# A change to a kernel

A Trainium2 kernel in raw Bass. Each change is traced through the code before it is run; then its result is given, and at the end why.

## The inputs

From the reference program:

~~~python
D_MODEL = 1024
BATCH = 1
SEQ = 256
DEPTH = 2
HEAD_DIM = 64
MIX_WIDTH = D_MODEL
FOX_HEADS = MIX_WIDTH // (4 * HEAD_DIM)
MOBA_HEADS = MIX_WIDTH // (4 * HEAD_DIM)
RWKV_HEADS = MIX_WIDTH // (2 * HEAD_DIM)
FOX_WIDTH = FOX_HEADS * HEAD_DIM
MOBA_WIDTH = MOBA_HEADS * HEAD_DIM
RWKV_WIDTH = RWKV_HEADS * HEAD_DIM
RWKV_DECAY_LORA = 64
RWKV_ICLR_LORA = 64
RWKV_GATE_LORA = 160
RWKV_GN_EPS = 64e-5
FOX_IN = 3 * FOX_WIDTH + FOX_HEADS
MOBA_IN = 3 * MOBA_WIDTH
RWKV_IN = 3 * RWKV_WIDTH + RWKV_DECAY_LORA + RWKV_ICLR_LORA + RWKV_GATE_LORA
IN_WIDTH = FOX_IN + MOBA_IN + RWKV_IN
FOX_QBLOCK = 128
MOBA_BLOCK = 256
MOBA_TOPK = 3
MOBA_QCHUNK = 32
ROPE_THETA = 500000.0
ROPE_DIM = HEAD_DIM // 4
FFN_DIM = 2816
MEM_LEN = 256
XATTN_HEADS = 4
XATTN_HEAD_DIM = 128
XATTN_WIDTH = XATTN_HEADS * XATTN_HEAD_DIM
NORM_EPS = 1e-6
CONV_WIDTH = 512
CONV_KSIZE = 3
ATTN_HEADS = 8
ATTN_WIDTH = ATTN_HEADS * HEAD_DIM
IDX_HEADS = 8
IDX_DIM = 64
INDEX_TOPK = 256
Q_BLOCK = 128
def setup_inputs(seed=0):
    out = dict(first_inputs(seed))
    for name, value in second_inputs(seed + 1).items():
        if name != "x":
            out[name + "_2"] = value
    return out
def setup_inputs(seed=0):
    import zlib
    import numpy as np
    out = dict(_drawn_inputs(seed))
    spreads = {}
    factors = {'ffn1_norm': 2.978,
     'fox_q_gain': 8.0,
     'fox_k_gain': 8.0,
     'moba_q_gain': 8.0,
     'moba_k_gain': 8.0,
     'rwkv_k_k': 4.614,
     'rwkv_ln_w': 4.202,
     'rwkv_ln_b': 3.519,
     'xattn_norm': 8.0,
     'xattn_mem_norm': 8.0,
     'xattn_q_gain': 8.0,
     'xattn_k_gain': 8.0,
     'ffn2_norm': 3.615,
     'q_norm_g_2': 29.268,
     'k_norm_g_2': 32.713,
     'norm_g_2': 2.811,
     'pool_scale_2': 8.0}
    for name, (base, spread) in spreads.items():
        noise = np.random.default_rng([zlib.crc32(name.encode()), seed]).standard_normal(out[name].shape)
        drawn = base * np.exp(spread * noise) if base else spread * noise
        out[name] = __import__('jax').numpy.asarray(drawn.astype(out[name].dtype))
    for name, factor in factors.items():
        out[name] = (out[name] * factor).astype(out[name].dtype)
    return out
~~~

## The kernel

This version passes the check below. Parts that the changes do not touch are left out, as marked.

~~~python
import numpy as np
import concourse.bass as bass
from concourse import mybir
F32 = mybir.dt.float32
F32R = mybir.dt.float32r
BF16 = mybir.dt.bfloat16
I32 = mybir.dt.int32
ACT = mybir.ActivationFunctionType
ALU = mybir.AluOpType
AX = mybir.AxisListType.X
P = 128
S = 256
NT = S // P
D = 1024
DEPTH = 2
FFN = 2816
NJ = FFN // 256
# ... lines 18 to 22 left out
UNITS_FFN = 6 * NJ
# ... lines 24 to 33 left out
PV_FFN1, PV_MIX, PV_X, PV_MEM, PV_FFN2, PV_XQ, PV_XK = 0, 8, 16, 24, 32, 40, 41
PV_MUL, PV_MUK, PV_MUR, PV_MUV, PV_KA, PV_KK, PV_RK, PV_A0, PV_N = 42, 45, 49, 53, 57, 61, 65, 69, 73
PV_XG = PV_N + 19
PV_OML, PV_OMK, PV_OMR, PV_OMV, PV_OMA = (PV_N + i for i in (0, 3, 7, 11, 15))
R_LW, R_LB, R_GQ, R_GK, R_FB, R_N = 0, 512, 1024, 1536, 2048, 2052
PW_NORM, PW_CONV, PW_PS, PW_N = 0, 8, 20, 24
Q_GQ, Q_GK, Q_N = 0, 512, 1024
# ... lines 41 to 83 left out
    def mark(self, ins, *what):
        self.n += 1
        if self.known:
            assert self.values[what] == self.n, what
        else:
            assert what not in self.values, what
            self.values[what] = self.n
        ins.then_inc(self.sem, 1)
# ... lines 92 to 97 left out
           "tile_done", "silu", "h_ready", "h_turned", "ht_hi", "ht_lo", "x_done", "z_act", "z_dve", "z_act1",
# ... lines 99 to 101 left out
class Program:
# ... lines 103 to 105 left out
        self.split_hi, self.split_lo, self.unit_used = s["split_hi"], s["split_lo"], s["unit_used"]
        self.turned, self.turned_hi, self.turned_lo = s["turned"], s["turned_hi"], s["turned_lo"]
        self.squares, self.mean_square, self.rstd = s["squares"], s["mean_square"], s["rstd"]
        self.tile_done = s["tile_done"]
        self.silu, self.h_ready, self.h_turned = s["silu"], s["h_ready"], s["h_turned"]
        self.ht_hi, self.ht_lo, self.x_done = s["ht_hi"], s["ht_lo"], s["x_done"]
# ... lines 112 to 121 left out
        self.s_start, self.s_tables, self.s_out = dma("loaded_start"), dma("loaded_tables"), dma("stored")
        self.d_par, self.d_rows, self.d_lora, self.d_mem = dma("d_par"), dma("d_rows"), dma("d_lora"), dma("d_mem")
        self.d_par2, self.d_rows2, self.d_lora2, self.d_band = (dma("d_par2"), dma("d_rows2"), dma("d_lora2"),
                                                                dma("d_band"))
# ... lines 126 to 130 left out
        self.X = sb("x_res", [P, NT, D], F32)
        self.AHI, self.ALO = sb("a_hi", [P, 8, S], F32R), sb("a_lo", [P, 8, S], F32R)
        self.HHI, self.HLO = sb("h_hi", [P, 2, S], F32R), sb("h_lo", [P, 2, S], F32R)
# ... lines 134 to 139 left out
        self.PS = nc.alloc_psum_tensor("ps", [P, 8 * 512], F32)
        self.places1()
        self.places2()
    def bank(self, b, n=512, nb=1):
        return self.PS[:, b * 512:b * 512 + (n if nb == 1 else nb * 512)]
    def c(self, name):
        o, n = COFF[name]
        return self.C[:, o:o + n]
# ... lines 148 to 158 left out
        self.XN, hsg = self.mem(NT, D), self.mem(2, NT, 256)
        self.H, self.SG = hsg[:, 0], hsg[:, 1]
        xn = self.XN.rearrange("p a b -> p (a b)")
        self.rows, self.LORA, self.PV, self.Z = self.mem(R_N), self.mem(3, 512), self.mem(96), self.mem(NT, ZN)
# ... lines 163 to 203 left out
        both = self.MEM.rearrange("p t d -> p (t d)")
# ... lines 205 to 216 left out
        self.slot = {n: self.mem(NT, 512) for n in SLOTS}
        self.ikw = self.mem(NT, 72)
        self.mg = [[self.mem(NT, 512) for h in range(2)] for branch in range(3)]
        self.rows2, self.PW, self.pv2 = self.mem(Q_N), self.mem(4, P), self.mem(PW_N)
# ... lines 221 to 256 left out
    def act_split(self, n=1):
        act = self.nc.scalar
        for _ in range(n):
            u, self.n_hi = self.n_hi, self.n_hi + 1
            if u >= UNITS:
                return
            if u >= RING:
                act.wait_ge(*self.unit_used(u - RING))
            act.wait_ge(self.s_load[u % RING], 16 * (u // RING + 1))
            self.split_hi.mark(act.activation(self.weights(self.whi, u), self.weights(self.raw, u), ACT.Copy), u)
    def dve_split(self, n=1):
        dve = self.nc.vector
        for _ in range(n):
            u, self.n_lo = self.n_lo, self.n_lo + 1
            if u >= UNITS:
                return
# ... lines 273 to 284 stand in the diff
            w = out.shape[1]
            a_h, a_l = ahi[:, kt, t * P:(t + 1) * P], alo[:, kt, t * P:(t + 1) * P]
            hi, lo = self.whi[i][:, kk, 0:w], self.wlo[i][:, kk, 0:w]
            pe.matmul(out, a_h, hi, start=start, stop=False, skip_group_check=True)
            pe.matmul(out, a_h, lo, start=False, stop=False, skip_group_check=True)
            last = pe.matmul(out, a_l, hi, start=False, stop=True, skip_group_check=True)
            if midway is not None and n == len(jobs) // 2 - 1:
                self.tile_done.mark(last, *midway)
        self.unit_used.mark(last, u)
        return u
    def pe_unit_turned(self, n, blocks, beside=()):
# ... lines 296 to 299 left out
        for kk in range(2):
            kt = 2 * n + kk
            for out, c, w, first, t in beside:
                hi, lo = self.whi[i][:, kk, c:c + w], self.wlo[i][:, kk, c:c + w]
# ... lines 304 to 307 left out
            for out, c, w, first in blocks:
                hi, lo = self.whi[i][:, kk, c:c + w], self.wlo[i][:, kk, c:c + w]
                pe.matmul(out, hi, self.AHI[:, kt, :], start=first and kt == 0, stop=False, skip_group_check=True)
# ... lines 311 to 319 stand in the diff
                                 for kk in range(2) for t in range(NT)], self.AHI, self.ALO,
                                late if u == 0 else ())
        return last
    def pe_turn(self, key, cols, banks, ready, kt0=0):
        pe = self.nc.tensor
        for k, src in enumerate(cols):
            pe.wait_ge(*ready[k * len(ready) // len(cols)])
            if k >= len(banks):
                pe.wait_ge(*self.turned_lo(key, kt0 + k - len(banks)))
# ... lines 329 to 334 stand in the diff
            act.wait_ge(*self.turned(key, kt0 + k))
            self.turned_hi.mark(act.activation(self.AHI[:, kt0 + k, :], self.bank(banks[k % len(banks)], S), ACT.Copy,
                                               scale=gain[:, k:k + 1] if gain is not None else 1.0), key, kt0 + k)
    def dve_turn(self, key, n, banks, gain=None, kt0=0):
        dve = self.nc.vector
        for k in range(n):
            ps, hi = self.bank(banks[k % len(banks)], S), self.AHI[:, kt0 + k, :].bitcast(F32)
            dve.wait_ge(*self.turned_hi(key, kt0 + k))
            if gain is None:
                ins = dve.tensor_tensor(self.ALO[:, kt0 + k, :], ps, hi, ALU.subtract)
            else:
                ins = dve.scalar_tensor_tensor(self.ALO[:, kt0 + k, :], ps, gain[:, k:k + 1], hi, ALU.mult,
                                               ALU.subtract)
            self.turned_lo.mark(ins, key, kt0 + k)
    def tiles(self, src, n=8, skip=0):
        return [[src[:, t, skip + k * P:skip + (k + 1) * P] for t in range(NT)] for k in range(n)]
    def rs(self, slot, t=None):
        o = 72 + 4 * slot
        return self.SM[:, o:o + NT] if t is None else self.SM[:, o + t:o + t + 1]
    def act_squares(self, key, src, junk, slot=0):
        act = self.nc.scalar
        o = 74 + 4 * slot
        for t in range(NT):
            act.wait_ge(*self.squares.last())
            self.squares.mark(act.activation(junk[t], src[:, t, :], ACT.Square,
                                             accum_out=self.SM[:, o + t:o + t + 1]), key, t)
    def dve_rstd(self, key, slot=0):
        dve = self.nc.vector
        o = 74 + 4 * slot
        dve.wait_ge(*self.squares(key, NT - 1))
        self.mean_square.mark(dve.tensor_scalar(self.rs(slot), self.SM[:, o:o + NT], 1.0 / D, EPS, ALU.mult, ALU.add),
                              key)
    def pool_rstd(self, key, slot=0):
# ... lines 368 to 371 left out
    def dve_add_half(self, l, what, h, banks, scale, unit, by_tile=False):
        dve = self.nc.vector
        if not by_tile:
            dve.wait_ge(*self.unit_used(unit))
        for t in range(NT):
            x = self.X[:, t, h * 512:(h + 1) * 512]
            if by_tile:
                dve.wait_ge(*(self.unit_used(unit) if t else self.tile_done(l, what, h)))
            ins = dve.scalar_tensor_tensor(x, self.bank(banks[t]), scale, x, ALU.mult, ALU.add)
# ... lines 381 to 465 stand in the diff
            pe.wait_ge(sem, value)
        self.pe_gemm(banks, 8, width=width, key=key, late=late)
    def act_cols(self, blk, l, g, unit, dst, col, bank, width=512, func=ACT.Copy):
        act = self.nc.scalar
        act.wait_ge(*self.unit_used(unit))
        self.z_act.mark(act.activation(dst[:, 0, col:col + width], self.bank(bank, width), func, scale=self.rs(0, 0)),
                        blk, l, g)
    def act_cols1(self, blk, l, g, unit, dst, col, bank, width=512, func=ACT.Copy):
        act = self.nc.scalar
        act.wait_ge(*self.unit_used(unit))
        self.z_act1.mark(act.activation(dst[:, 1, col:col + width], self.bank(bank, width), func, scale=self.rs(0, 1)),
                         blk, l, g)
    def dve_cols(self, blk, l, g, unit, dst, col, bank, width=512):
        dve = self.nc.vector
        dve.wait_ge(*self.unit_used(unit))
        self.z_dve.mark(dve.tensor_scalar(dst[:, 1, col:col + width], self.bank(bank, width), self.rs(0, 1), None,
                                          ALU.mult), blk, l, g)
    def dve_head_norm(self, key, x, nh, hd, tmp, sm, m, gain=None):
# ... lines 484 to 490 left out
    def dve_head_scale(self, key, x, nh, hd, sm, m, pooled, gain=None):
# ... lines 492 to 520 left out
    def act_turn_plain(self, key, dst, n, b, turned, m, gain=1.0):
# ... lines 522 to 580 left out
    def act_mix_squares(self, l):
# ... lines 582 to 589 stand in the diff
        dve, x = self.nc.vector, self.rs(0)
        dve.wait_ge(*self.squares(("mix", l), 1, 1))
        self.mean_square.mark(dve.tensor_tensor(x, self.part[:, 0:2], self.part[:, 2:4], ALU.add), ("mix", l), "sum")
        dve.wait_ge(*self.mean_square(("mix", l), "sum"))
        self.mean_square.mark(dve.tensor_scalar(x, x, 1.0 / D, EPS, ALU.mult, ALU.add), ("mix", l))
        dve.wait_ge(*self.rstd(("mix", l)))
        for t in range(NT):
            self.diag.mark(dve.tensor_scalar(self.DG[:, t, :], self.c("ident"), self.rs(0, t), None, ALU.mult), l, t)
    def pe_mix_turn(self, l):
        pe, banks = self.nc.tensor, (4, 5, 6, 7)
        for k in range(8):
            pe.wait_ge(*(self.turned_lo(("mix", l), k - 4) if k >= 4 else self.diag(l, 1)))
# ... lines 602 to 852 left out
    def dve_rw_inv0(self, l):
        dve, m = self.nc.vector, self.rw_dve
        for t, g in self.GROUPS4:
            T = self.T2[t][g]
# ... lines 857 to 860 left out
        for t, g in self.GROUPS4:
            T, eye = self.T2[t][g], self.c("ident64").unsqueeze(1).to_broadcast([P, 8, HD])
            T = T.rearrange("p a h c -> p (a h) c")
            dve.wait_ge(*m("TI 0", l, t, g))
            m.mark(dve.tensor_tensor(T, T, eye, ALU.add), "T", l, t, g, 0)
    def pe_rw_level(self, l, lv):
# ... lines 867 to 875 left out
        for t, g in self.GROUPS4:
            T, X = self.T2[t][g], self.XG[t][g]
# ... lines 878 to 887 left out
    def dve_rw_level(self, l, lv):
# ... lines 889 to 891 left out
            m.mark(dve.tensor_tensor(self.XG[t][g], self.x4(t, g), self.b4(f"low{lv}"), ALU.mult), "X", l, t, g, lv)
        for t, g in self.GROUPS4:
            n = 2 if lv < 5 else 1
            T = self.T2[t][g][:, 0:n].rearrange("p a h c -> p (a h c)")
# ... lines 896 to 906 left out
        first = t == 0 and c == 0
# ... lines 908 to 985 left out
        ps = self.bank(6, 256).rearrange("p (h d) -> p h d", h=4)
# ... lines 987 to 1093 left out
        gain = R_GQ if q else R_GK
# ... lines 1095 to 1171 left out
        m.mark(act.activation(ab, ab, ACT.Exp, scale=-1.0), "exp", l)
        act.wait_ge(*m.last())
        m.mark(act.activation(ab, ab, ACT.Ln, bias=1.0), "log", l)
# ... lines 1175 to 1195 left out
        pe, key = self.nc.tensor, self.akey(l, fox, qt)
        nk, qs = P * (qt + 1), slice(qt * P, (qt + 1) * P)
# ... lines 1198 to 1214 left out
        dve, m, key, SB = self.nc.vector, self.at_dve, self.akey(l, fox, qt), self.aSB[fox, qt]
        nk, scale = P * (qt + 1), float(HD) ** -0.5
# ... lines 1217 to 1227 left out
        key = self.akey(l, fox, qt)
# ... lines 1229 to 1235 left out
        key = self.akey(l, fox, qt)
# ... lines 1237 to 1240 left out
        before = {(True, 0): self.rw_act("exp before", l, 1), (True, 1): self.rw_dve("kk", l, 3),
                  (False, 0): self.at_dve(("fox", l, 1), "out")}
# ... lines 1243 to 1338 left out
    def pe_xa_values(self, l, i):
# ... lines 1340 to 1344 left out
        for n in range(2):
            h = 2 * hp + n
            for k in range(NT):
                ins = pe.matmul(self.bank(hp)[:, n * S + t * P:n * S + (t + 1) * P], self.kV[:, k, h * P:(h + 1) * P],
# ... lines 1349 to 1367 stand in the diff
        self.pe_xa_scores(l, 2)
        self.pe_xa_length(l, 1)
# ... lines 1370 to 1375 left out
        self.pe_xo(l, 0, 0)
        self.pe_xa_probs(l, 3)
        self.pe_xa_values(l, 2)
# ... lines 1379 to 1385 stand in the diff
        for n in range(2):
            o = 2 * i + n
            self.xa_act.mark(act.activation(self.xP[i][:, n, :], self.bank(4 + i)[:, n * S:(n + 1) * S], ACT.Exp,
                                            scale=self.xrq[:, o:o + 1], bias=self.xmx[:, o:o + 1],
# ... lines 1390 to 1394 left out
    def act_xo(self, l, hp):
        act = self.nc.scalar
        act.wait_ge(*self.xa_pe("values", l, 2 * hp + 1))
        self.turned_hi.mark(act.activation(self.AHI[:, 2 * hp:2 * hp + 2, :],
# ... lines 1399 to 1407 stand in the diff
        act.wait_ge(*self.xa_dve("q", l))
# ... lines 1409 to 1417 left out
        self.act_xa_moved(l, 3)
# ... lines 1419 to 1424 stand in the diff
        dve.wait_ge(*self.xa_pe("length", l, hp))
# ... lines 1426 to 1445 left out
    def dve_xo(self, l, hp):
        dve = self.nc.vector
        dve.wait_ge(*self.turned_hi(("xo", l), hp))
        self.turned_lo.mark(dve.tensor_tensor(self.ALO[:, 2 * hp:2 * hp + 2, :],
                                              self.bank(hp).rearrange("p (k s) -> p k s", k=2),
# ... lines 1451 to 1460 stand in the diff
        self.dve_xa_length(l, 0)
# ... lines 1462 to 1473 left out
        self.dve_split(2)
# ... lines 1475 to 1480 stand in the diff
        for hp in range(2):
# ... lines 1482 to 1484 left out
    def unit(self, l, stage):
        first = {"ffn1": 0, "z": 66, "kv": 94, "wo_a": 102, "wo_b": 106, "xq": 110, "xo": 114, "ffn2": 118}
        return l * UNITS1 + first[stage]
    def unit2(self, l, stage):
        first = {"p": 0, "outs": 69, "w_o": 81}
# ... lines 1490 to 1496 left out
        pe, banks = self.nc.tensor, self.ZB[g]
# ... lines 1498 to 1531 left out
    def pe_mix(self, l):
# ... lines 1533 to 1630 left out
        for h in range(2):
            self.pe_wo_a(l, h, 0)
# ... lines 1633 to 1640 stand in the diff
        self.act_turn(("mix", l), 8, (4, 5, 6, 7), self.PV[:, PV_MIX:PV_MIX + 8])
# ... lines 1642 to 1720 left out
        self.act_turn(("wo_a", l), 2, (2, 3), kt0=2)
        self.act_rw_norm(l, 1)
# ... lines 1723 to 1728 stand in the diff
        self.dve_turn(("mix", l), 8, (4, 5, 6, 7), self.PV[:, PV_MIX:PV_MIX + 8])
# ... lines 1730 to 1824 left out
        self.dve_turn(("wo_b", l), 4, (4, 5, 6, 7), kt0=4)
        self.dve_split(3)
# ... lines 1827 to 1832 stand in the diff
        self.pool_rstd(("mix", l))
# ... lines 1834 to 1849 left out
    def group(self, name):
        g = self.GROUPS.index(name)
        first = 4 * g - 3 * (g > 1)
        dst = self.ikw if name == "ik" else self.slot[name] if name in self.slot else self.mg[name[2]][name[1]]
        return self.unit2(self.layer, "p") + first, ((2 * g) % 3, (2 * g + 1) % 3), dst
    def pe_group(self, l, name, n):
        pe, g = self.nc.tensor, self.GROUPS.index(name)
        self.layer = l
        unit, banks, dst = self.group(name)
        assert self.n_pe == unit + n
        late = []
        if n == 0:
            if g > 1:
                pe.wait_ge(*self.z_act1("p", l, self.GROUPS[g - 2]))
            if g > 0:
                late = [self.z_act("p", l, self.GROUPS[g - 1])]
        if g == 0:
            pe.wait_ge(*self.turned_lo(("p2", l), 2 * n + 1))
        if name == "ik":
            self.pe_unit_keys(banks, late)
            return
        self.pe_unit([(self.bank(banks[t]), kk, 2 * n + kk, t, n == 0 and kk == 0) for t in range(NT)
                      for kk in range(2)], self.AHI, self.ALO, late, 2)
    def pe_unit_keys(self, banks, late):
# ... lines 1874 to 1876 left out
        hi, lo = self.weights(self.whi, u), self.weights(self.wlo, u)
        for t in range(NT):
            if t:
                for sem, value in late:
# ... lines 1881 to 1889 left out
    def act_group(self, l, name):
        act = self.nc.scalar
        self.layer = l
        unit, banks, dst = self.group(name)
# ... lines 1894 to 1966 left out
        gain = self.rows2[:, Q_GK:Q_GK + 512] if name == "k" else self.rows2[:, Q_GQ:Q_GQ + 512]
# ... lines 1968 to 1985 left out
        nk, first = P * (qt + 1), HD * (h % 2)
        bank, slot = (4 + h % 2, h // 2) if qt == 0 else (4 + 2 * (h // 4) + h % 2, (h // 2) % 2)
# ... lines 1988 to 1990 left out
        nk, qs = P * (qt + 1), slice(qt * P, (qt + 1) * P)
# ... lines 1992 to 2006 left out
        nk = P * (qt + 1)
# ... lines 2008 to 2014 left out
        for n, (ps, sb) in enumerate(self.sp_banks(qt)):
# ... lines 2016 to 2030 left out
        dve, m, nk = self.nc.vector, self.sp_dve, P * (qt + 1)
# ... lines 2032 to 2047 left out
        for n, (ps, sb) in enumerate(self.sp_banks(qt)):
# ... lines 2049 to 2088 left out
        for half in range(2):
# ... lines 2090 to 2097 left out
        act, (hi, lo) = self.nc.scalar, self.place(name, half)
# ... lines 2099 to 2109 left out
        dve, (hi, lo) = self.nc.vector, self.place(name, half)
# ... lines 2111 to 2195 left out
        act, (hi, lo) = self.nc.scalar, self.place("conv", half)
# ... lines 2197 to 2201 left out
        dve, (hi, lo) = self.nc.vector, self.place("conv", half)
# ... lines 2203 to 2213 left out
        pe, banks = self.nc.tensor, self.OUT_BANKS[name, h]
# ... lines 2215 to 2222 left out
        hi, lo = self.place(name, half)
# ... lines 2224 to 2226 left out
        banks, g, x = self.OUT_BANKS[name, h], self.mg[self.MG[name]][h], self.mg[0][h]
# ... lines 2228 to 2265 left out
    def pe_wo(self, l, h, half, n):
        pe = self.nc.tensor
        i = 2 * half + n
        pe.wait_ge(*self.turned_lo(("w_o", l), i))
        if i == 0:
            pe.wait_ge(*(self.turned_lo(("w_o", l), 1) if h == 0 else self.merge("gated", l, 0, "attn", 1)))
        self.pe_unit([(self.bank(4 + 2 * h + t), kk, 2 * i + kk, t, i == 0 and kk == 0) for t in range(NT)
                      for kk in range(2)], self.AHI, self.ALO,
                     midway=(l, "out", h) if l == DEPTH - 1 and h == 1 and i == 3 else None)
    def x_banks(self, l):
        return (4, 5, 2, 3) if l else (4, 5, 6, 7)
# ... lines 2277 to 2285 stand in the diff
        self.pe_sp_index(l)
        self.pe_group(l, "k", 3)
# ... lines 2288 to 2346 left out
        for half in range(2):
# ... lines 2348 to 2357 left out
        self.pe_wo_turn(l, 1)
# ... lines 2359 to 2371 stand in the diff
        self.act_group(l, "ik")
        self.act_split(3)
# ... lines 2374 to 2443 left out
        if l + 1 < DEPTH:
            self.act_load2(l + 1)
# ... lines 2446 to 2457 stand in the diff
        self.dve_split(5)
# ... lines 2459 to 2549 left out
        self.dve_split(3)
# ... lines 2551 to 2556 stand in the diff
    def pool_block2(self, l):
        self.pool_rstd(("p2", l))
        for name in ("k", "q"):
            self.pool_sp_norm(l, name)
    def act_load1(self, l):
        act, a = self.nc.scalar, self.a
        if l:
            act.wait_ge(*self.x_done(l - 1, "xa", 1))
            act.wait_ge(*self.turned_lo(("ffn2", l - 1), 7))
        act.dma_start(self.PV[:, 0:PV_N], a["pv1"][l]).then_inc(self.d_par, 16)
    def act_load_rows(self, l):
        act, a = self.nc.scalar, self.a
        act.dma_start(self.LORA, a["lora"][l].rearrange("k p n -> p k n")).then_inc(self.d_lora, 16)
        if l:
            act.wait_ge(*self.x_done(l - 1, "xa", 1))
# ... lines 2572 to 2581 left out
    def act_load2(self, l):
# ... lines 2583 to 2587 left out
        else:
            act.wait_ge(*self.x_done(DEPTH - 1, "xa", 1))
            act.wait_ge(*self.turned_lo(("ffn2", DEPTH - 1), 7))
        act.dma_start(self.pv2[:, 0:PW_N], a["pv2"][l]).then_inc(self.d_par2, 16)
        act.dma_start(self.rows2, a["rows2"][l].to_broadcast([P, Q_N])).then_inc(self.d_rows2, 16)
        act.dma_start(self.PW, a["poolw"][l].rearrange("g p n -> p g n")).then_inc(self.d_lora2, 16)
    def pe_program(self):
# ... lines 2595 to 2604 stand in the diff
        act, a, n = self.nc.scalar, self.a, COFF["ident"][1]
        act.dma_start(self.C[:, 0:n], a["consts"][:, 0:n]).then_inc(self.s_start, 16)
        self.act_load1(0)
        act.dma_start(self.X[:, 1, :], a["x"].rearrange("(t p) d -> p t d", p=P)[:, 1, :]).then_inc(self.s_start, 16)
        act.wait_ge(*self.cleared("all"))
        self.act_split(1)
        for l in range(DEPTH):
            act.wait_ge(self.d_par, 16 * (l + 1))
# ... lines 2613 to 2662 left out
def units(w):
    k, n = w.shape
    pad = -n % 512
    if pad:
        w = np.concatenate([w, np.zeros((k, pad), w.dtype)], 1)
    return w.reshape(k // 256, 2, P, (n + pad) // 512, 512).transpose(3, 0, 2, 1, 4).reshape(-1, P, 1024)
def ffn_units(w_in, w_out):
# ... lines 2670 to 2679 stand in the diff
    n = {k: np.asarray(v) for k, v in inputs.items()}
    seq, pv1, rows1, lora, pv2, rows2, poolw = [], [], [], [], [], [], []
    for l in range(DEPTH):
# ... lines 2683 to 2746 left out
~~~

## The check

Each version is built for the chip and then run in the instruction-level simulator with its race detector on. The run must end, and the outputs must be finite and agree with the reference within bounds. A version can fail by a data race, a semaphore race, a deadlock, NaN or inf, wrong values, a read of memory that it has not written, or a refusal by the build. The simulator fills memory that was never written with NaN and refuses most reads of bytes that still belong to an earlier tile.

## Change 1, to the kernel above

~~~diff
--- before.py
+++ after.py
@@ -273,12 +273,14 @@
             dve.wait_ge(*self.split_hi(u))
             self.split_lo.mark(dve.tensor_tensor(self.weights(self.wlo, u), self.weights(self.raw, u),
                                                  self.weights(self.whi, u).bitcast(F32), ALU.subtract), u)
-    def pe_unit(self, jobs, ahi, alo, late=(), late_at=1, midway=None):
+    def pe_unit(self, jobs, ahi, alo, late=(), late_at=1, midway=None, between=None):
         pe = self.nc.tensor
         u, self.n_pe = self.n_pe, self.n_pe + 1
         i = u % RING
         pe.wait_ge(*self.split_lo(u))
         for n, (out, kk, kt, t, start) in enumerate(jobs):
+            if between is not None and n == len(jobs) - 1:
+                between()
             if n == late_at:
                 for sem, value in late:
                     pe.wait_ge(sem, value)
@@ -311,9 +313,9 @@
                 pe.matmul(out, hi, self.ALO[:, kt, :], start=False, stop=False, skip_group_check=True)
                 last = pe.matmul(out, lo, self.AHI[:, kt, :], start=False, stop=True, skip_group_check=True)
         self.unit_used.mark(last, u)
-    def pe_gemm(self, banks, nk, kt0=0, width=512, key=None, first=True, late=()):
-        pe = self.nc.tensor
-        for u in range(nk // 2):
+    def pe_gemm(self, banks, nk, kt0=0, width=512, key=None, first=True, late=(), units=None):
+        pe = self.nc.tensor
+        for u in range(nk // 2) if units is None else units:
             if key is not None:
                 pe.wait_ge(*self.turned_lo(key, kt0 + 2 * u + 1))
             last = self.pe_unit([(self.bank(banks[t], width), kk, kt0 + 2 * u + kk, t, first and u == 0 and kk == 0)
@@ -329,6 +331,48 @@
             for t in range(NT):
                 ins = pe.transpose(self.bank(banks[k % len(banks)])[:, t * P:(t + 1) * P], src[t], self.c("ident"))
             self.turned.mark(ins, key, kt0 + k)
+    TURN_BANKS = {"ffn1": (6, 7, 0, 2), "xa": (4, 5, 6, 7), "ffn2": (0, 1, 2, 3)}
+    def pe_turn_x(self, key, banks, ready, k0, n):
+        pe = self.nc.tensor
+        pe.wait_ge(*ready)
+        for k in range(k0, k0 + n):
+            for t in range(NT):
+                ins = pe.transpose(self.bank(banks[k % 4])[:, t * P:(t + 1) * P], self.X[:, t, k * P:(k + 1) * P],
+                                   self.c("ident"))
+            self.turned.mark(ins, key, k)
+    def act_turn_x(self, key, banks, gain, k0, n, slot=0):
+        act = self.nc.scalar
+        for k in range(k0, k0 + n):
+            act.wait_ge(*self.turned(key, k))
+            self.turned_hi.mark(act.activation(self.AHI[:, (k + slot) % 8, :], self.bank(banks[k % 4], S), ACT.Copy,
+                                               scale=gain[:, k:k + 1]), key, k)
+    def dve_turn_x(self, key, banks, gain, k0, n, slot=0):
+        dve = self.nc.vector
+        for k in range(k0, k0 + n):
+            place = (k + slot) % 8
+            dve.wait_ge(*self.turned_hi(key, k))
+            self.turned_lo.mark(dve.scalar_tensor_tensor(self.ALO[:, place, :], self.bank(banks[k % 4], S),
+                                                         gain[:, k:k + 1], self.AHI[:, place, :].bitcast(F32), ALU.mult,
+                                                         ALU.subtract), key, k)
+    def early(self, stage, l):
+        if stage == "p2":
+            return ("p2", l), self.x_banks(l), self.pv2[:, PW_NORM:PW_NORM + 8], (self.d_par2, 16 * (l + 1)), 0
+        o = {"ffn1": PV_FFN1, "xa": PV_X, "ffn2": PV_FFN2}[stage]
+        return ((stage, l), self.TURN_BANKS[stage], self.PV[:, o:o + 8], (self.d_par, 16 * (l + 1)),
+                4 if stage == "ffn2" else 0)
+    def pe_early(self, stage, l, ready):
+        key, banks, gain, loaded, slot = self.early(stage, l)
+        self.pe_turn_x(key, banks, ready, 0, 4)
+    def act_early_turn(self, stage, l):
+        key, banks, gain, loaded, slot = self.early(stage, l)
+        self.nc.scalar.wait_ge(*loaded)
+        self.act_turn_x(key, banks, gain, 0, 4, slot)
+    def dve_early_turn(self, stage, l):
+        key, banks, gain, loaded, slot = self.early(stage, l)
+        self.nc.vector.wait_ge(*loaded)
+        self.dve_turn_x(key, banks, gain, 0, 4, slot)
+    def after_ffn(self, l, f):
+        return None if f == "ffn1" else ("ffn1", l + 1) if l + 1 < DEPTH else ("p2", 0)
     def act_turn(self, key, n, banks, gain=None, kt0=0):
         act = self.nc.scalar
         for k in range(n):
@@ -381,85 +425,152 @@
             if by_tile and t == 0:
                 self.x_done.mark(ins, l, what, h, "first tile")
         self.x_done.mark(ins, l, what, h)
-    FFN_TURN = {"ffn1": (6, 7, 0, 1, 2, 3), "ffn2": (0, 1, 2, 3, 6, 7)}
     def pe_ffn(self, l, f, ready):
         pe = self.nc.tensor
-        key = (f, l)
-        self.pe_turn(key, self.tiles(self.X), self.FFN_TURN[f], [ready[0]] * 3 + [ready[1]] * 5)
-        for j in range(NJ):
-            if j:
-                pe.wait_ge(*self.h_ready(key, j - 1, 1))
+        key, banks, last = (f, l), self.TURN_BANKS[f], NJ - 1
+        for u in range(4):
+            pe.wait_ge(*self.turned_lo(key, 2 * u + 1))
+            self.pe_ffn_in(f, 0, u)
+            if u < 2:
+                self.pe_turn_x(key, banks, ready, 4 + 2 * u, 2)
+        for j in range(1, NJ):
+            if j > 1:
+                pe.wait_ge(*self.h_ready(key, 0 if j == 2 else j - 1, 1))
             for u in range(4):
-                if j == 0:
-                    pe.wait_ge(*self.turned_lo(key, 2 * u + 1))
-                self.pe_unit([(self.bank(4 + t), kk, 2 * u + kk, t, u == 0 and kk == 0)
-                              for kk in range(2) for t in range(NT)], self.AHI, self.ALO)
-            if j:
-                self.pe_ffn_out(key, j - 1)
-            pe.wait_ge(*self.h_ready(key, j, 1))
-            pe.wait_ge(*(self.ht_lo(key, j - 1, 1) if j else self.turned_lo(key, 7)))
-            for kk in range(2):
-                for t in range(NT):
-                    ins = pe.transpose(self.bank(6 + kk)[:, t * P:(t + 1) * P], self.H[:, t, kk * P:(kk + 1) * P],
-                                       self.c("ident"))
-                self.h_turned.mark(ins, key, j, kk)
-        self.pe_ffn_out(key, NJ - 1)
-    def pe_ffn_out(self, key, j):
-        pe = self.nc.tensor
-        pe.wait_ge(*self.ht_lo(key, j, 1))
+                self.pe_ffn_in(f, j, u)
+            if j == last:
+                break
+            if j > 1:
+                if j == 2:
+                    pe.wait_ge(*self.h_ready(key, 1, 1))
+                pe.wait_ge(*self.ht_lo(key, j - 2, 1))
+                for h in range(2):
+                    self.pe_ffn_out(j - 2, h)
+            self.pe_h_turn(key, j - 1, (6, 7))
+        self.pe_h_turn(key, last - 1, (6, 7))
+        pe.wait_ge(*self.ht_lo(key, last - 2, 1))
         for h in range(2):
-            self.pe_unit([(self.bank(2 * t + h), kk, kk, t, j == 0 and kk == 0) for kk in range(2) for t in range(NT)],
-                         self.HHI, self.HLO)
+            self.pe_ffn_out(last - 2, h)
+        self.pe_h_turn(key, last, (4, 5))
+        pe.wait_ge(*self.ht_lo(key, last - 1, 1))
+        self.pe_ffn_out(last - 1, 0)
+        pe.wait_ge(*self.ht_lo(key, last, 1))
+        self.pe_ffn_out(last, 0)
+        self.pe_ffn_out(last - 1, 1)
+        if self.after_ffn(l, f) is not None:
+            self.pe_early(*self.after_ffn(l, f), self.x_done(l, f, 0))
+        self.pe_ffn_out(last, 1, midway=(l, f, 1))
+    def pe_ffn_in(self, f, j, u):
+        b, slot = 2 if j == 1 else 4, 4 if f == "ffn2" else 0
+        self.pe_unit([(self.bank(b + t), kk, (2 * u + kk + slot) % 8, t, u == 0 and kk == 0) for kk in range(2)
+                      for t in range(NT)], self.AHI, self.ALO)
+    def h_buffer(self, j):
+        return self.XN[:, 0, 0:512].rearrange("p (t c) -> p t c", t=NT) if j % 2 else self.H
+    def pe_h_turn(self, key, j, banks):
+        pe = self.nc.tensor
+        pe.wait_ge(*self.h_ready(key, j, 1))
+        if 0 < j < NJ - 1:
+            pe.wait_ge(*self.ht_lo(key, j - 1, 1))
+        for kk in range(2):
+            for t in range(NT):
+                ins = pe.transpose(self.bank(banks[kk])[:, t * P:(t + 1) * P], self.h_buffer(j)[:, t, kk * P:(kk + 1) * P],
+                                   self.c("ident"))
+            self.h_turned.mark(ins, key, j, kk)
+    def h_place(self, j):
+        o = 4 + 2 * (j - NJ + 2)
+        return (self.AHI[:, o:o + 2, :], self.ALO[:, o:o + 2, :]) if j >= NJ - 2 else (self.HHI[:, :, :], self.HLO[:, :, :])
+    def pe_ffn_out(self, j, h, midway=None):
+        jobs = [(self.bank(2 * t + h), kk, kk, t, j == 0 and kk == 0) for kk in range(2) for t in range(NT)]
+        if midway is not None:
+            jobs.sort(key=lambda job: job[3])
+        self.pe_unit(jobs, *self.h_place(j), midway=midway)
+    def h_bank(self, j, kk):
+        return (4 if j == NJ - 1 else 6) + kk
+    def act_silu(self, l, f, j):
+        act, key, u0 = self.nc.scalar, (f, l), self.unit(l, f)
+        act.wait_ge(*self.unit_used(u0 + (3, 7, 11)[j] if j < 3 else u0 + 6 * j - 1))
+        for t in range(NT):
+            self.silu.mark(act.activation(self.SG[:, t, :], self.bank((2 if j == 1 else 4) + t, 256), ACT.Silu,
+                                          scale=self.rs(0, t)), key, j, t)
+    def act_h_turn(self, key, j):
+        act = self.nc.scalar
+        for kk in range(2):
+            act.wait_ge(*self.h_turned(key, j, kk))
+            self.ht_hi.mark(act.activation(self.h_place(j)[0][:, kk, :], self.bank(self.h_bank(j, kk), S), ACT.Copy),
+                            key, j, kk)
     def act_ffn(self, l, f, gain):
         act = self.nc.scalar
-        key = (f, l)
-        self.act_turn(key, 8, self.FFN_TURN[f], gain)
+        key, banks, slot = (f, l), self.TURN_BANKS[f], 4 if f == "ffn2" else 0
         if l == 0 and f == "ffn1":
+            self.act_early_turn(f, l)
             self.act_split(AHEAD - 1)
+        self.act_split(1)
+        self.act_turn_x(key, banks, gain, 4, 2, slot)
+        self.act_split(1)
+        self.act_turn_x(key, banks, gain, 6, 2, slot)
         self.act_squares(key, self.X, [self.XN[:, t, :] for t in range(NT)])
-        u0 = self.unit(l, f)
+        self.act_split(2)
+        act.wait_ge(*self.rstd(key))
         for j in range(NJ):
             self.act_early(l, f, j)
-            self.act_split(4)
-            if j == 0:
-                act.wait_ge(*self.rstd(key))
-            act.wait_ge(*self.unit_used(u0 + (6 * j + 1 if j else 3)))
-            for t in range(NT):
-                self.silu.mark(act.activation(self.SG[:, t, :], self.bank(4 + t, 256), ACT.Silu, scale=self.rs(0, t)),
-                               key, j, t)
             if j:
+                self.act_split(4)
+            self.act_silu(l, f, j)
+            if j > 1:
                 self.act_split(2)
-            for kk in range(2):
-                act.wait_ge(*self.h_turned(key, j, kk))
-                self.ht_hi.mark(act.activation(self.HHI[:, kk, :], self.bank(6 + kk, S), ACT.Copy), key, j, kk)
-        self.act_split(2)
+            if j in range(1, NJ - 1):
+                self.act_h_turn(key, j - 1)
+            if j == NJ - 1:
+                self.act_h_turn(key, j - 1)
+                self.act_h_turn(key, j)
+        self.act_split(4)
+        if self.after_ffn(l, f) is not None:
+            self.act_early_turn(*self.after_ffn(l, f))
+    def dve_h(self, key, j):
+        dve = self.nc.vector
+        for t in range(NT):
+            dve.wait_ge(*self.silu(key, j, t))
+            self.h_ready.mark(dve.scalar_tensor_tensor(self.h_buffer(j)[:, t, :], self.bank((2 if j == 1 else 4) + t)[:, 256:512],
+                                                       self.rs(0, t), self.SG[:, t, :], ALU.mult, ALU.mult),
+                              key, j, t)
+    def dve_h_turn(self, key, j):
+        dve, (hi, lo) = self.nc.vector, self.h_place(j)
+        for kk in range(2):
+            dve.wait_ge(*self.ht_hi(key, j, kk))
+            self.ht_lo.mark(dve.tensor_tensor(lo[:, kk, :], self.bank(self.h_bank(j, kk), S), hi[:, kk, :].bitcast(F32),
+                                              ALU.subtract), key, j, kk)
     def dve_ffn(self, l, f, gain):
         dve = self.nc.vector
-        key = (f, l)
-        self.dve_turn(key, 8, self.FFN_TURN[f], gain)
+        key, banks, slot = (f, l), self.TURN_BANKS[f], 4 if f == "ffn2" else 0
         if l == 0 and f == "ffn1":
+            self.dve_early_turn(f, l)
             self.dve_split(AHEAD - 1)
+        self.dve_split(1)
+        self.dve_turn_x(key, banks, gain, 4, 2, slot)
+        self.dve_split(1)
+        self.dve_turn_x(key, banks, gain, 6, 2, slot)
         self.dve_rstd(key)
+        self.dve_split(2)
+        dve.wait_ge(*self.rstd(key))
         for j in range(NJ):
             if j == 2 and f == "ffn1":
                 self.dve_rw_params(l)
-            self.dve_split(4)
-            if j == 0:
-                dve.wait_ge(*self.rstd(key))
-            for t in range(NT):
-                dve.wait_ge(*self.silu(key, j, t))
-                self.h_ready.mark(dve.scalar_tensor_tensor(self.H[:, t, :], self.bank(4 + t)[:, 256:512],
-                                                           self.rs(0, t), self.SG[:, t, :], ALU.mult, ALU.mult),
-                                  key, j, t)
             if j:
+                self.dve_split(4)
+            self.dve_h(key, j)
+            if j in range(2, NJ - 1):
                 self.dve_split(2)
-            for kk in range(2):
-                dve.wait_ge(*self.ht_hi(key, j, kk))
-                self.ht_lo.mark(dve.tensor_tensor(self.HLO[:, kk, :], self.bank(6 + kk, S),
-                                                  self.HHI[:, kk, :].bitcast(F32), ALU.subtract), key, j, kk)
-        for h in range(2):
-            self.dve_split(1)
-            self.dve_add_half(l, f, h, (h, 2 + h), 0.5, self.unit(l, f) + UNITS_FFN - 2 + h)
+            if j:
+                self.dve_h_turn(key, j - 1)
+        self.dve_split(2)
+        self.dve_h_turn(key, NJ - 1)
+        self.dve_split(2)
+        unit = self.unit(l, f) + UNITS_FFN - 3
+        self.dve_add_half(l, f, 0, (0, 2), 0.5, unit)
+        if self.after_ffn(l, f) is not None:
+            self.dve_early_turn(*self.after_ffn(l, f))
+        self.dve_split(2)
+        self.dve_add_half(l, f, 1, (1, 3), 0.5, unit + 2, by_tile=True)
     def pe_cols(self, blk, l, g, banks, width=512, need=(), late=(), key=None):
         pe = self.nc.tensor
         for sem, value in need:
@@ -582,8 +693,8 @@
         act = self.nc.scalar
         for h in range(2):
             cols = slice(h * 512, (h + 1) * 512)
-            act.wait_ge(*self.x_done(l, "ffn1", h))
             for t in range(NT):
+                act.wait_ge(*(self.x_done(l, "ffn1", h) if t or h == 0 else self.x_done(l, "ffn1", h, "first tile")))
                 self.squares.mark(act.activation(self.XN[:, t, cols], self.X[:, t, cols], ACT.Square,
                                                  accum_out=self.part[:, 2 * h + t:2 * h + t + 1]), ("mix", l), h, t)
     def dve_mix_scale(self, l):
@@ -1349,19 +1460,20 @@
                                 self.xPT[i][:, (2 * n + k) * P:(2 * n + k + 1) * P], start=k == 0, stop=k == NT - 1,
                                 skip_group_check=True)
         self.xa_pe.mark(ins, "values", l, i)
-    def pe_xo(self, l, h, half):
+    def pe_xo(self, l, h, half, between=None):
         pe = self.nc.tensor
         pe.wait_ge(*self.turned_lo(("xo", l), half))
         if half == 0:
             pe.wait_ge(*self.xa_act("exp", l, 2 * h + 1, 1))
         self.pe_unit([(self.bank(4 + 2 * h + t), kk, 2 * half + kk, t, half == 0 and kk == 0) for t in range(NT)
-                      for kk in range(2)], self.AHI, self.ALO)
+                      for kk in range(2)], self.AHI, self.ALO, between=between)
     def pe_xa(self, l):
         pe = self.nc.tensor
-        self.pe_turn(("xa", l), self.tiles(self.X), (4, 5, 6, 7), [self.x_done(l, "mix", h) for h in range(2)])
         for n in range(4):
             pe.wait_ge(*self.turned_lo(("xa", l), 2 * n + 1))
             self.pe_unit_turned(n, [(self.half((0, 1), i), i * P, P, i % 2 == 0) for i in range(4)])
+            if n < 2:
+                self.pe_turn_x(("xa", l), self.TURN_BANKS["xa"], self.x_done(l, "mix", 1), 4 + 2 * n, 2)
         self.pe_xa_scores(l, 0)
         self.pe_xa_length(l, 0)
         self.pe_xa_scores(l, 1)
@@ -1379,7 +1491,7 @@
         self.pe_xa_values(l, 3)
         self.pe_xo(l, 1, 0)
         self.pe_xo(l, 0, 1)
-        self.pe_xo(l, 1, 1)
+        self.pe_xo(l, 1, 1, between=lambda: self.pe_early("ffn2", l, self.x_done(l, "xa", 0)))
     def act_xa_exp(self, l, i):
         act, (hp, t) = self.nc.scalar, self.PAIRS[i]
         act.wait_ge(*self.xa_dve("shift", l, i))
@@ -1399,9 +1511,13 @@
                                            self.bank(hp).rearrange("p (k s) -> p k s", k=2), ACT.Copy), ("xo", l), hp)
     def act_xa(self, l):
         act, m = self.nc.scalar, self.xa_act
-        self.act_turn(("xa", l), 8, (4, 5, 6, 7), self.PV[:, PV_X:PV_X + 8])
-        self.act_squares(("xa", l), self.X, [self.XN[:, t, :] for t in range(NT)])
-        self.act_split(3)
+        key, banks, gain, loaded, slot = self.early("xa", l)
+        self.act_split(1)
+        self.act_turn_x(key, banks, gain, 4, 2)
+        self.act_split(1)
+        self.act_turn_x(key, banks, gain, 6, 2)
+        self.act_squares(key, self.X, [self.XN[:, t, :] for t in range(NT)])
+        self.act_split(1)
         two = lambda x, hp: x[:, 2 * hp:2 * hp + 2, :]
         act.wait_ge(*self.unit_used(self.unit(l, "xq") + 3))
         m.mark(act.activation(two(self.xQT, 1), self.bank(1).rearrange("p (h k) -> p h k", h=2), ACT.Copy), "q", l)
@@ -1419,6 +1535,7 @@
         self.act_split(1)
         self.act_xo(l, 1)
         self.act_split(3)
+        self.act_early_turn("ffn2", l)
     def dve_xa_length(self, l, hp):
         dve, o = self.nc.vector, 4 * hp
         four = lambda x: x[:, o:o + 4].rearrange("p (t n) -> p t n", t=NT)
@@ -1451,10 +1568,14 @@
                                               self.AHI[:, 2 * hp:2 * hp + 2, :].bitcast(F32), ALU.subtract), ("xo", l), hp)
     def dve_xa(self, l):
         dve, m = self.nc.vector, self.xa_dve
-        self.dve_turn(("xa", l), 8, (4, 5, 6, 7), self.PV[:, PV_X:PV_X + 8])
-        dve.wait_ge(*self.squares(("xa", l), NT - 1))
+        key, banks, gain, loaded, slot = self.early("xa", l)
+        self.dve_split(1)
+        self.dve_turn_x(key, banks, gain, 4, 2)
+        self.dve_split(1)
+        self.dve_turn_x(key, banks, gain, 6, 2)
+        dve.wait_ge(*self.squares(key, NT - 1))
         m.mark(dve.tensor_scalar(self.xev, self.SM[:, 74:76], P * EPS / D, P * EPS * EPS, ALU.mult, ALU.add), "eps", l)
-        self.dve_split(3)
+        self.dve_split(1)
         dve.wait_ge(*self.unit_used(self.unit(l, "xq") + 3))
         m.mark(dve.tensor_copy(self.xQT[:, 0:2, :], self.bank(0).rearrange("p (h k) -> p h k", h=2)), "q", l)
         dve.wait_ge(*m("eps", l))
@@ -1475,6 +1596,8 @@
         self.dve_xo(l, 1)
         for h in range(2):
             self.dve_split(2 - h)
+            if h:
+                self.dve_early_turn("ffn2", l)
             self.dve_add_half(l, "xa", h, (4 + 2 * h, 5 + 2 * h), 1.0, self.unit(l, "xo") + 2 + h)
     def pool_xa(self, l):
         pool = self.nc.gpsimd
@@ -1633,8 +1756,10 @@
             self.pe_wo_a(l, h, 1)
         self.pe_turn(("wo_b", l), [[self.Y[:, t, k * P:(k + 1) * P] for t in range(NT)] for k in range(4)], (4, 5, 6, 7),
                      [self.rw_dve("out", l, 1)], kt0=4)
-        for h in range(2):
-            self.pe_gemm((2 * h, 2 * h + 1), 4, kt0=4, key=("wo_b", l), first=False)
+        self.pe_gemm((0, 1), 4, kt0=4, key=("wo_b", l), first=False)
+        self.pe_gemm((2, 3), 4, kt0=4, key=("wo_b", l), first=False, units=(0,))
+        self.pe_early("xa", l, self.x_done(l, "mix", 0))
+        self.pe_gemm((2, 3), 4, kt0=4, key=("wo_b", l), first=False, units=(1,))
     def act_mix(self, l):
         act = self.nc.scalar
         self.act_mix_squares(l)
@@ -1723,6 +1848,7 @@
         self.act_split(3)
         self.act_turn(("wo_b", l), 4, (4, 5, 6, 7), kt0=4)
         self.act_split(4)
+        self.act_early_turn("xa", l)
     def dve_mix(self, l):
         dve = self.nc.vector
         self.dve_mix_scale(l)
@@ -1827,6 +1953,7 @@
         for h in range(2):
             self.dve_add_half(l, "mix", h, (2 * h, 2 * h + 1), 1.0, self.unit(l, "wo_b") + 2 * h + 1)
             if h == 0:
+                self.dve_early_turn("xa", l)
                 self.dve_split(2)
     def pool_mix(self, l):
         pool = self.nc.gpsimd
@@ -2277,9 +2404,10 @@
     def pe_block2(self, l):
         pe = self.nc.tensor
         before = (DEPTH - 1, "ffn2") if l == 0 else (l - 1, "out")
-        self.pe_turn(("p2", l), self.tiles(self.X), self.x_banks(l), [self.x_done(*before, h) for h in range(2)])
         for n in range(4):
             self.pe_group(l, "iq", n)
+            if n < 2:
+                self.pe_turn_x(("p2", l), self.x_banks(l), self.x_done(*before, 1), 4 + 2 * n, 2)
         self.pe_group(l, "ik", 0)
         for n in range(3):
             self.pe_group(l, "k", n)
@@ -2359,13 +2487,18 @@
         self.pe_wo(l, 1, 0, 1)
         for h in range(2):
             for n in range(2):
+                if (h, n) == (1, 1) and l + 1 < DEPTH:
+                    self.pe_early("p2", l + 1, self.x_done(l, "out", 0))
                 self.pe_wo(l, h, 1, n)
     def act_block2(self, l):
         act = self.nc.scalar
-        act.wait_ge(self.d_par2, 16 * (l + 1))
-        self.act_turn(("p2", l), 8, self.x_banks(l), self.pv2[:, PW_NORM:PW_NORM + 8])
-        self.act_squares(("p2", l), self.X, [self.XN[:, t, :] for t in range(NT)])
-        self.act_split(4)
+        key, banks, gain, loaded, slot = self.early("p2", l)
+        self.act_split(1)
+        self.act_turn_x(key, banks, gain, 4, 2)
+        self.act_split(1)
+        self.act_turn_x(key, banks, gain, 6, 2)
+        self.act_squares(key, self.X, [self.XN[:, t, :] for t in range(NT)])
+        self.act_split(2)
         act.wait_ge(*self.rstd(("p2", l)))
         self.act_group(l, "iq")
         self.act_split(1)
@@ -2446,12 +2579,17 @@
         self.act_split(3)
         self.act_wo_turn(l, 1)
         self.act_split(5)
+        if l + 1 < DEPTH:
+            self.act_early_turn("p2", l + 1)
     def dve_block2(self, l):
         dve = self.nc.vector
-        dve.wait_ge(self.d_par2, 16 * (l + 1))
-        self.dve_turn(("p2", l), 8, self.x_banks(l), self.pv2[:, PW_NORM:PW_NORM + 8])
-        self.dve_rstd(("p2", l))
-        self.dve_split(5)
+        key, banks, gain, loaded, slot = self.early("p2", l)
+        self.dve_split(1)
+        self.dve_turn_x(key, banks, gain, 4, 2)
+        self.dve_split(1)
+        self.dve_turn_x(key, banks, gain, 6, 2)
+        self.dve_rstd(key)
+        self.dve_split(3)
         self.dve_sp_index(l, "iq")
         self.dve_split(1)
         self.dve_sp_index(l, "ik")
@@ -2551,6 +2689,8 @@
         self.dve_wo_turn(l, 1)
         self.dve_split(1)
         for h in range(2):
+            if h and l + 1 < DEPTH:
+                self.dve_early_turn("p2", l + 1)
             self.dve_split(2)
             self.dve_add_half(l, "out", h, (4 + 2 * h, 5 + 2 * h), 1.0, self.unit2(l, "w_o") + 5 + 2 * h,
                               by_tile=l == DEPTH - 1 and h == 1)
@@ -2595,10 +2735,12 @@
         pe = self.nc.tensor
         pe.wait_ge(self.s_start, 48)
         for l in range(DEPTH):
-            self.pe_ffn(l, "ffn1", [self.x_done(l - 1, "ffn2", h) if l else (self.s_start, 48) for h in range(2)])
+            if l == 0:
+                self.pe_early("ffn1", 0, (self.s_start, 48))
+            self.pe_ffn(l, "ffn1", self.x_done(l - 1, "ffn2", 1) if l else (self.s_start, 48))
             self.pe_mix(l)
             self.pe_xa(l)
-            self.pe_ffn(l, "ffn2", [self.x_done(l, "xa", h) for h in range(2)])
+            self.pe_ffn(l, "ffn2", self.x_done(l, "xa", 1))
         for l in range(DEPTH):
             self.pe_block2(l)
     def act_program(self):
@@ -2670,10 +2812,10 @@
     both = np.stack([w_in[:, :FFN].reshape(D, NJ, 256), w_in[:, FFN:].reshape(D, NJ, 256)], 2)
     both = both.reshape(4, 2, P, NJ, 512).transpose(3, 0, 2, 1, 4).reshape(NJ, 4, P, 1024)
     out = w_out.reshape(NJ, 2, P, 2, 512).transpose(0, 3, 2, 1, 4).reshape(NJ, 2, P, 1024)
-    seq = [both[0]]
-    for j in range(1, NJ):
-        seq += [both[j], out[j - 1]]
-    return np.concatenate(seq + [out[NJ - 1]])
+    seq = [both[0], both[1]]
+    for j in range(2, NJ):
+        seq += [both[j], out[j - 2]]
+    return np.concatenate(seq + [np.stack([out[NJ - 2][0], out[NJ - 1][0], out[NJ - 2][1], out[NJ - 1][1]])])
 def kernel(**inputs):
     import concourse.bacc as bacc
     from concourse.bass_utils import run_bass_kernel_spmd as run
~~~

### Trace

1. Hunks, in the diff's order.
 - `pe_unit`: a `between` callback before the last job. `pe_gemm`: a `units` subset.
 - New `pe_turn_x`, `act_turn_x`, `dve_turn_x` and `early` helpers: columns k of X through `banks[k % 4]` into AHI/ALO place `(k + slot) % 8`.
 - FFN: j=0 in banks 4/5, j=1 in 2/3, later j in 4/5. H double-buffered (odd j in XN). Last two h pieces placed in AHI/ALO 4..7. Out units reordered, and h=1 added by tile.
 - `act_mix_squares`: first-tile wait.
 - xo, xa, mix, block2: the turn of columns 0..3 moves into the end of the stage before; columns 4..7 turn between the first units. Splits are redistributed.
 - `pe_program`: `ready` is now the h=1 mark. `ffn_units`: host order of weights.

2. FFN unit numbers. In units: j=0 is 0..3, j=1 is 4..7, j=2 is 8..11; then out(0) is 12,13 and j=3 is 14..17. `u0 + 6 * j - 1` gives 17 for j=3 and 59 for j=10. Out(8) is 60,61; then (9,0)=62, (10,0)=63, (9,1)=64, (10,1)=65. Host order `out[9][0], out[10][0], out[9][1], out[10][1]` agrees. DVE waits for 66-3=63 for half 0 and `unit + 2`=65 for half 1. The counts agree.

3. Do the splits still total 66 per FFN? ACT: 1+1+2, 4 for each of ten j, 2 for each of nine, then 4: 4+40+18+4=66. DVE: 4+40+16+2+2+2=66. In xa, 3 becomes 1+1+1. The totals are preserved.

4. Turn banks in the FFN. For ffn1 (6,7,0,2), k=4,5 reuse 6,7 after `turned_lo(key, 1)`, and k=6,7 reuse 0,2 after `turned_lo(key, 3)`. j=1 then writes banks 2,3 after u=3 waited for `turned_lo(key, 7)`. out(0) starts banks 0..3 after `h_ready(key, 1, 1)`, which frees 2,3. h_turn(10) uses 4,5 after `h_ready(key, 10, 1)`. These uses are ordered.

5. H and HHI reuse. dve_h(3) writes XN after silu(3), which follows unit 17; PE issued h_turn(1) before that, and the tensor page says MATMULs complete in program order. HHI for j is written after `h_turned(key, j, kk)`, which follows out(j-1). Pieces 9 and 10 go to AHI 4..7 only after j=10's in units read AHI. The early turn after an FFN writes places 0..3, disjoint from them.

6. Is SG, still a single buffer, safe? silu(1) overwrites SG after `unit_used(u0 + 7)`, while dve_h(0) reads it. Units 4..7 no longer wait for `h_ready(key, 0, 1)`. The only remaining link is `split_lo(7)`: DVE has split indices through 3+AHEAD before dve_h(0). With AHEAD at most 3, unit 7's split follows dve_h(0) on the DVE queue; with 4 or more, as long as AHEAD does not exceed RING, nothing orders the pair. The same condition applies to silu(2) against dve_h(1). AHEAD is in the lines left out, so this stays open.

7. xa's early turn in mix. Half 0 of mix is banks 0,1 and half 1 banks 2,3; turn banks are 4..7, freed by `turned_lo(("wo_b", l), 7)`. After it, xq units write `self.half((0, 1), i)`, banks 0/1, already read under `x_done(l, "mix", 0)`. Half 1's banks 2,3 are not touched by those units.

8. ffn2's early turn in xa. `between` waits for `x_done(l, "xa", 0)`; that DVE add needs unit xo+2, PE's preceding unit, so the wait is satisfiable. Places 4..7 do not meet xo's kt 0..3. j=0 writes banks 4,5, which are half 0's and already added. Half 1's banks 6,7 are first written by h_turn(0), after `pe_turn_x` waited for x_done half 1. Who last read banks 2,3 within xa is in lines left out.

9. The next layer's ffn1 after ffn2. Early banks 6,7 are free by `ht_lo(key, last - 1, 1)`, and 0,2 by `x_done(l, f, 0)`. j=0 writes 4,5, free by `ht_lo(key, last, 1)`. Half 1's banks 1,3 are written only after the k=4 turn waited for `x_done(l - 1, "ffn2", 1)`. Ordered.

10. p2 after the last ffn2 (block2, l=0). The removed `pe_turn` waited for both x_done halves before any group. Now `pe_group(l, "iq", 0)` precedes `pe_turn_x(..., self.x_done(*before, 1), ...)`. For iq, g=0, so banks are `((2 * g) % 3, (2 * g + 1) % 3)` = (0,1). Its job order is t0 kk0, t0 kk1, t1 kk0; the third job starts bank 1.

11. Who still reads bank 1? `self.dve_add_half(l, f, 1, (1, 3), 0.5, unit + 2, by_tile=True)` reads bank 1 at t=0 for ffn2's second half. What does PE wait for before iq's third job? `split_lo(u)`; `turned_lo(("p2", 0), 1)` from `if g == 0`; `late` is empty because g is 0. DVE program order is add half 0, `dve_early_turn`, `dve_split(2)`, add half 1. So `turned_lo(("p2", 0), 1)` is marked before the add that reads bank 1.

12. Could `split_lo` close it? By the count of step 3, all splits before add half 1 already include iq's first unit, since AHEAD is at least 1. PE's earlier `x_done(l, f, 0)` covers banks 0 and 2 only. PE itself produced bank 1 in unit 65, which says nothing about DVE's read. No wait closes this: PE's matmul with start into bank 1 and DVE's read of bank 1 are unordered. The PSUM page counts a TensorE write against a VectorE read of one bank and quadrant as a collision. DVE still has turns k=2,3 and two splits to do, so overlap or an overwrite of the sum is plausible as well.

13. The l=1 hand-over: block2's half 1 sits in banks 6,7 and iq writes 0,1, so the same reordering is harmless there. Early places 0..3 do not meet w_o's kt 6,7 in the last unit. Deadlock looks unlikely: at each `between` the DVE splits needed lie within units already used, provided AHEAD does not exceed RING.

14. Weighing: step 11 follows from printed lines on every schedule. Step 6, if AHEAD is 4 or more and does not exceed RING, is met earlier and is of the same kind. The forecast is a data race, most firmly bank 1 between iq's first unit and the second-half add of the last ffn2.

Verdict before the run: it fails with a data race (chance of passing: 5 in 100).

### Result

The version failed with a data race.

~~~text
PsumBankConflict: PSUM bank conflict (core 0): DVE READ(ps) and the earlier PE WRITE(ps) both use PSUM bank 1, partitions 0-31, and nothing orders them: the earlier instruction is PE instruction #7264 and engine DVE is only synchronized with PE instructions through #7246.
Prior Instruction I-8300 :  PE Matmult out=[dt.float32@ps_set+512:[[4096, 128], [1, 512]]] in=[dt.float32r@whi0_set+512:[[1024, 128], [1, 512]], dt.float32r@a_lo_set+384:[[2048, 128], [1, 128]]] start_tensor_calc=False stop_tensor_calc=True tile_size=(128, 128) tile_position=(0, 0)  update:S[unit_used]++1
Current Instruction I-16454 : DVE TensorScalarPtr wait:S[tile_done]>=4 out=[dt.float32@x_res_set+512:[[2048, 128], [1, 512]]] in=[dt.float32@ps_set+512:[[4096, 128], [1, 512]], 0.5, dt.float32@x_res_set+512:[[2048, 128], [1, 512]]] op0=AluOpType.mult reverse0=False op1=AluOpType.add reverse1=False apply_transpose=False is_tensor_scalar_addr=False is_scalar_tensor_tensor=True is_tensor_tensor_scan=False negate_second_output=False  update:S[x_done]++1
~~~

## Trying a fix

Steps 10 to 12 found it. The prior instruction writes `ps_set+512`, bank 1, from `a_lo_set+384` (kt 1, t 1): `iq` unit 0's last job. The current one, `wait:S[tile_done]>=4`, is the first-tile half-1 add. PE needs `x_done(DEPTH - 1, "ffn2", 1, "first tile")` before its third job.

~~~diff
--- before.py
+++ after.py
@@ -1991,4 +1991,6 @@
             if g > 0:
                 late = [self.z_act("p", l, self.GROUPS[g - 1])]
+            if g == 0 and l == 0:
+                late = [self.x_done(DEPTH - 1, "ffn2", 1, "first tile")]
         if g == 0:
             pe.wait_ge(*self.turned_lo(("p2", l), 2 * n + 1))
~~~

`pe_group` passes `late` with `late_at` 2, exactly the first job on bank 1, so that write follows DVE's read. Bank 3 is not written by `iq`. The add needs only ffn2's last unit, already issued, so no deadlock arises. At `l` 1 half 1 uses banks 6 and 7 and needs no wait. The mark exists because ffn2 adds by tile. The remaining risk is an unseen fault later in block 2, likely small. Chance of passing: 88 in 100.

The patched version passed the check.

The run confirms that the check finds no fault left; the patched version was not run on a chip. The wait cures the fault and gives up only the overlap of `iq`'s tile-1 jobs with DVE's work up to the end of the add's first tile, which includes what is left of the early turn and the two splits. A wait in `pe_block2` ahead of the groups would also serve, but would hold tile 0 too. The forecast's "needs only ffn2's last unit" is false: `dve_early_turn` and `dve_split(2)` stand before the add on DVE's queue.

## Why change 1 failed

The rule comes from the message and the Trainium skill's PSUM page: a TensorE write and a VectorE read of one bank and quadrant must be ordered. Before the change, the removed `pe_turn` waited for both `x_done` halves ahead of any group. By that page a chip could be harmed too, depending on the timing: overlap raises an error and spoils the read; an earlier write destroys the sum.

The trace in hindsight. The forecast before the run was right, and steps 10 to 12 decided it. The counts of steps 2 and 3 recompute: 4+40+18+4 and 4+40+16+2+2+2 both give 66, and 66-3+2 gives 65.

Step 6 left `SG` open because `AHEAD` is not printed. The patched version keeps those lines and passes, so the check raises no fault there; the printed lines alone do not show what orders the pair. Step 8's doubt over banks 2 and 3 within xa also rested on left-out lines, and the pass settles it for the check. Step 13 supposes that `AHEAD` does not exceed `RING`; the patched version ran to its end with the same lines.

To carry over. When a stage's first matmuls are moved ahead of the wait that covered the previous stage's PSUM reads, list each bank those matmuls open and find, per bank, a wait, direct or through other engines' waits, on a mark made by its last read or by a later compute instruction on the reader's queue. A mark made earlier on the reader's own queue does not serve.
